# A change to a kernel

A Trainium2 kernel in Tile. Each change is traced through the code before it is run; then its result is given, and at the end why.

## The inputs

From the reference program:

~~~python
D_MODEL = 1024
BATCH = 1
SEQ = 1024
DEPTH = 2
EPS = 1e-6
ROPE_THETA = 10000.0
MASK_VALUE = -1e30
DN_HEADS = 4
DN_DK = 128
DN_DV = 128
DN_CONV = 4
DN_CHUNK = 64
SC_CHANNELS = 512
SC_CONV = 3
HG_HEADS = 4
HG_DK = 128
HG_DV = 128
HG_CHUNK = 64
SWA_PATTERNS = ((128, 1), (512, 4), (2048, 16))
SWA_HEADS = 4
SWA_DH = 128
FFN_HIDDEN = -(-8 * D_MODEL // (3 * 256)) * 256
DN_W = DN_HEADS * DN_DK
DN_VW = DN_HEADS * DN_DV
AB_SPLITS = (2 * DN_W + DN_VW, DN_VW, DN_HEADS, DN_HEADS, SC_CHANNELS, SC_CHANNELS, SC_CHANNELS)
AB_IN = sum(AB_SPLITS)
AB_OUT = DN_VW + SC_CHANNELS
HG_W = HG_HEADS * HG_DK
HG_VW = HG_HEADS * HG_DV
SWA_W = len(SWA_PATTERNS) * SWA_HEADS * SWA_DH
CD_SPLITS = (HG_W, HG_W, HG_VW, HG_VW, SWA_W, SWA_W, SWA_W)
CD_IN = sum(CD_SPLITS)
CD_OUT = HG_VW + SWA_HEADS * SWA_DH
N_EVEN = (DEPTH + 1) // 2
N_ODD = DEPTH // 2
kernel_name = 'hybrid_deltanet_shortconv_hgrn2_dilated_swa'
_drawn_inputs = setup_inputs
def setup_inputs(seed: int = 0) -> dict:
    key = jax.random.key(seed)
    keys = iter(jax.random.split(key, 24))
    f32 = jnp.float32
    def dense(shape, fan_in):
        return jax.random.normal(next(keys), shape, f32) * (fan_in ** -0.5)
    def gain(shape):
        return 1.0 + 0.02 * jax.random.normal(next(keys), shape, f32)
    x = jax.random.normal(next(keys), (BATCH, SEQ, D_MODEL), f32)
    norm_mix_g = gain((DEPTH, D_MODEL))
    norm_ffn_g = gain((DEPTH, D_MODEL))
    norm_final_g = gain((D_MODEL,))
    ab_w_in = dense((N_EVEN, D_MODEL, AB_IN), D_MODEL)
    dn_conv_w = dense((N_EVEN, DN_CONV, 2 * DN_W + DN_VW), DN_CONV)
    dn_a_log = jnp.log(jax.random.uniform(next(keys), (N_EVEN, DN_HEADS), f32, 1.0, 16.0))
    dt = jnp.exp(jax.random.uniform(next(keys), (N_EVEN, DN_HEADS), f32, math.log(1e-3), math.log(1e-1)))
    dn_dt_bias = dt + jnp.log(-jnp.expm1(-dt))
    dn_norm_g = gain((N_EVEN, DN_DV))
    sc_conv_w = dense((N_EVEN, SC_CONV, SC_CHANNELS), SC_CONV)
    ab_w_out = dense((N_EVEN, AB_OUT, D_MODEL), AB_OUT)
    cd_w_in = dense((N_ODD, D_MODEL, CD_IN), D_MODEL)
    hg_lower_bounds = 0.1 * jax.random.normal(next(keys), (N_ODD, HG_W), f32)
    hg_norm_g = gain((N_ODD, HG_DV))
    cd_w_out = dense((N_ODD, CD_OUT, D_MODEL), CD_OUT)
    ffn_w_gate = dense((DEPTH, D_MODEL, FFN_HIDDEN), D_MODEL)
    ffn_w_up = dense((DEPTH, D_MODEL, FFN_HIDDEN), D_MODEL)
    ffn_w_down = dense((DEPTH, FFN_HIDDEN, D_MODEL), FFN_HIDDEN)
    return {'x': x, 'norm_mix_g': norm_mix_g, 'norm_ffn_g': norm_ffn_g, 'norm_final_g': norm_final_g,
            'ab_w_in': ab_w_in, 'dn_conv_w': dn_conv_w, 'dn_a_log': dn_a_log, 'dn_dt_bias': dn_dt_bias,
            'dn_norm_g': dn_norm_g, 'sc_conv_w': sc_conv_w, 'ab_w_out': ab_w_out,
            'cd_w_in': cd_w_in, 'hg_lower_bounds': hg_lower_bounds, 'hg_norm_g': hg_norm_g,
            'cd_w_out': cd_w_out, 'ffn_w_gate': ffn_w_gate, 'ffn_w_up': ffn_w_up, 'ffn_w_down': ffn_w_down}
def setup_inputs(seed=0):
    import zlib
    import numpy as np
    out = dict(_drawn_inputs(seed))
    spreads = {}
    factors = {'norm_ffn_g': 3.262, 'norm_final_g': 2.998, 'dn_norm_g': 7.178, 'hg_norm_g': 8.0}
    for name, (base, spread) in spreads.items():
        noise = np.random.default_rng([zlib.crc32(name.encode()), seed]).standard_normal(out[name].shape)
        drawn = base * np.exp(spread * noise) if base else spread * noise
        out[name] = jnp.asarray(drawn.astype(out[name].dtype))
    for name, factor in factors.items():
        out[name] = (out[name] * factor).astype(out[name].dtype)
    return out
~~~

## The kernel

This version passes the check below. Parts that the changes do not touch are left out, as marked.

~~~python
from contextlib import ExitStack
import numpy as np
import concourse.bass as bass
import concourse.tile as tile
from concourse import mybir
from concourse._compat import with_exitstack
F32 = mybir.dt.float32
F32R = mybir.dt.float32r
I32 = mybir.dt.int32
AF = mybir.ActivationFunctionType
ALU = mybir.AluOpType
PSUM = bass.MemoryType.PSUM
DRAM = bass.MemoryType.DRAM
MULT, ADD, SUB, MAX, MIN = ALU.mult, ALU.add, ALU.subtract, ALU.max, ALU.min
P = 128
T_LEN = 1024
DM = 1024
KT = DM // P
NH = 2
HT = 512
# ... lines 21 to 23 left out
NF = 22
KH = KT // 2
ND = 4 * (NF // 2) * P
SB = 256
PAIRS = [(None, h) for h in range(4)] + [(p, h) for p in (1, 2, 0) for h in range(4)]
VSETS = (8, 10, 44, 46)
# ... lines 30 to 37 left out
    for layer in range(2):
        n += [("g", layer, f) for f in range(NF)] + [("u", layer, f) for f in range(NF)]
    return {k: i for i, k in enumerate(n)}
W_AT = weight_chunks()
@with_exitstack
def hybrid_trunk_kernel(ctx: ExitStack, tc: tile.TileContext, x_t, w_all, w_down, w_ba, vecs, c_f, c_i, c_rope, out):
    nc = tc.nc
    V, S, G, T = nc.vector, nc.scalar, nc.gpsimd, nc.tensor
    dma = nc.sync.dma_start
    def pool(name, side="left", space=None):
        kw = {} if space is None else {"space": space}
        if space is None:
            kw["side"] = side
        if space is not DRAM:
            kw["reuse_waits"] = "tile"
        return tc.tile_pool(name=name, bufs=1, **kw)
    hnp = ctx.enter_context(pool("hnp"))
    ring = ctx.enter_context(pool("ring", side="right"))
# ... lines 56 to 73 left out
    def psu():
        return ps.tile([P, HT], F32, tag="u", name="psu", bufs=3)
    def psm():
        return ps.tile([P, HT], F32, tag="m", name="psm", bufs=3)
    def split(hi, lo, src, eng=V):
        S.copy(hi, src)
        eng.tensor_tensor(lo, src, hi.bitcast(F32), op=SUB)
    def unit():
        return ring.tile([P, 2, DM], F32R, tag="w", name="w", bufs=4)
# ... lines 83 to 86 left out
            raw = ring.tile([P, DM], F32, tag="raw", name="raw", bufs=2)
# ... lines 88 to 94 left out
    def mm3(o, terms, first=True, last=True, late=False, **kw):
# ... lines 96 to 109 left out
    def proj(w, hn, order=range(KT), o=None, first=True, last=True, late=False):
        o = psu() if o is None else o
        mm3(o, [(w[0][:, k, :], w[1][:, k, :], hk(hn, 0, k), hk(hn, 1, k)) for k in order], first, last, late)
        return o
    def quarter(pool_=None, name="hn"):
        p, n = (hnp, 8) if pool_ is None else (pool_, 6)
        return tuple(p.tile([P, KH, HT], F32R, tag="hn", name=name + "hl"[z], bufs=n) for z in range(2))
# ... lines 117 to 119 left out
    vsum = dr.tile([4, 2, P, DM], F32, name="vsum")
    class Trunk:
# ... lines 122 to 129 left out
        def begin(self, half, src, ds=range(KT)):
# ... lines 131 to 136 left out
        def at(self, half, d):
            return self.h[half][d // KH][:, d % KH, :]
        def piece(self, half, d, eng=None, cols=ALL, n=None, alone=True):
# ... lines 140 to 153 left out
        def sums(self, half, cols=ALL, ahead=0):
# ... lines 155 to 177 left out
        def rms(self, half, cols=ALL, ahead=0):
# ... lines 179 to 198 left out
        def scale(self, half, row, pb, ks=range(KT)):
# ... lines 200 to 202 left out
        def norm(self, half, row, dg=None):
            pb = self.spread(self.rms(half) if dg is None else dg)
            hn = [quarter(), quarter()]
# ... lines 206 to 209 left out
    def splits(q, src, ks=((0, 2), (2, 4)), eng=V):
# ... lines 211 to 220 left out
    class Up:
        def __init__(self, layer, left):
# ... lines 223 to 225 left out
            self.sums_d = dr.tile([4, P, ND], F32, name=f"sd{layer}")
# ... lines 227 to 233 left out
        def raw(self, kind, f, spare=False):
            t = self.left.tile([P, DM], F32, tag="spare", name="raw", bufs=1) if spare else \
                ring.tile([P, DM], F32, tag="raw", name="raw", bufs=2)
# ... lines 237 to 242 left out
        def part(self, f, src, left, right, later=None, u=None):
# ... lines 244 to 261 left out
        def sums_late(self, a, b, s):
            G.tensor_tensor(b[:, :HT], a[:, :HT], b[:, :HT], op=SUB)
            G.tensor_tensor(a[:, HT:], a[:, HT:], s[:, :HT], op=SUB)
# ... lines 265 to 272 left out
        def prod(self, o, f, name, b, first=True, last=True, ks=range(KH), late=False):
            w = self.units[f][name]
            mm3(o, [(w[0][:, k, :], w[1][:, k, :], b[0][:, k, :], b[1][:, k, :]) for k in ks], first, last, late,
                skip_group_check=True)
        def p1(self, f, b, late=False):
            self.x[f] = psu()
            self.prod(self.x[f], f, "a11", b, late=late)
# ... lines 280 to 282 left out
        def snap(self, f):
            g = self.g1[f] = self.gate()
            S.copy(g, self.x[f])
# ... lines 286 to 294 left out
        def p5(self, f, t1, z):
            self.z[f] = z
            self.prod(z, f, "s1", t1, late=f == 2)
        def kept(self, left, name):
            if left:
                return self.scratch(name)
            return self.right.tile([P, HT], F32, tag="kr", name=name, bufs=2)
        def p6(self, f, t2):
            self.prod(self.x[f], f, "s2", t2, first=False)
            s = self.u2[f] = self.kept(f < 3, "u2")
            S.copy(s, self.x[f])
        def p7(self, f, t3):
            self.prod(self.x[f], f, "s3", t3, first=False)
        def add22(self, f):
            c = self.c22[f] = self.kept(f >= 3, "c22")
            S.copy(c, self.x[f])
            V.tensor_tensor(c, c, self.z[f], op=ADD)
        def hidden(self):
            return self.right.tile([P, HT], F32, tag="hid", name="hid", bufs=4)
        def end21(self, f, t4):
            x = self.x.pop(f)
            self.prod(x, f, "a22", t4, first=False)
            h = self.first.pop() if self.first else self.hidden()
            V.tensor_tensor(h, self.g1.pop(f), x, op=MULT)
            dma(self.hid[0, f], h)
            self.tiles[f] = [h]
        def end12(self, f, b22):
            z = self.z.pop(f)
            self.prod(z, f, "s4", b22, first=False)
            del self.units[f]
            h = self.hidden()
            V.tensor_tensor(h, self.u2.pop(f), z, op=ADD)
            S.activation(h, h, AF.Silu)
            G.tensor_tensor(h, h, self.c22.pop(f), op=MULT)
            self.late.append(lambda: dma(self.hid[1, f], h))
            self.tiles[f].append(h)
        def end(self, f, t4, b22):
            self.end21(f, t4)
            self.end12(f, b22)
            self.late.pop()()
# ... lines 335 to 340 left out
        def combine(self, f):
            g = f - NF // 2
            if g < 0:
                h0, h1 = self.tiles.pop(f)
                V.tensor_tensor(h0, h1, h0, op=SUB)
                dma(self.ts[0, f], h0)
                return
            (h0, h1), (t2, t3) = self.tiles.pop(f), self.mid.pop(f)
            V.tensor_tensor(t2, h1, t2, op=SUB)
            V.tensor_tensor(t3, h1, t3, op=SUB)
            V.tensor_tensor(h0, h0, t2, op=SUB)
# ... lines 352 to 379 stand in the diff
            self.part(f, src, left, right, todo.append, u)
            return todo[0]
        def run(self, tr, row, b11, b21, hx, close, left, right):
            E = mybir.EngineType
            with tc.manual_schedule(engines={E.PE, E.DVE, E.Activation, E.Pool}):
                b22, t3, t4 = self.turn(tr, row, b11, b21, hx, close, left, right)
            t1, t2 = self.t12
            with tc.manual_schedule(engines={E.PE, E.DVE, E.Activation, E.Pool, E.SP}):
                self.p7(2, t3)
                for f in range(3, NF - 1):
                    self.pair(f, b11, b21, b22, t1, t2, t3, t4)
                self.last_pair(b11, b21, b22, t1, t2, t3, t4, hx)
# ... lines 392 to 398 stand in the diff
            if f == 3:
                a, b, s = self.w3
                self.sums_late(a, b, s)
                self.combine(0)
# ... lines 403 to 418 left out
            if f > 3:
                self.block_load()
            s = self.sums(an, bn)
            self.end21(f - 1, t4)
# ... lines 423 to 435 stand in the diff
            self.part_c(n, bn)
            self.a = an
            self.p7(f, t3)
        def last_pair(self, b11, b21, b22, t1, t2, t3, t4, hx):
            f = NF - 1
            raws = []
            def spare():
                return self.left.tile([P, DM], F32, tag="spare", name="raw", bufs=1)
            def other():
                return self.left.tile([P, DM], F32, tag="s", name="raw", bufs=1)
            def turn():
                return ring.tile([P, DM], F32, tag="raw", name="raw", bufs=2)
# ... lines 448 to 451 left out
            def operand(p=None):
                raw, n = raws.pop(0)
                q = (p or hnp).tile([P, KH, HT], F32R, tag="hn", name="hidq", bufs=6 if p else 8)
                split(q[:, 0:n, :], q[:, 2:2 + n, :], raw)
                self.lead.append(q)
            def ask_w(raw):
                i = len(self.lead_w) * DM
                dma(raw, w_down[self.layer][0, 0][:, i:i + DM])
                self.lead_w.append(raw)
            def weight(i):
                u = unit()
                split(u[:, 0, :], u[:, 1, :], self.lead_w[i])
                self.lead_w[i] = u
            self.p1(f, b11)
            ask(0, spare())
            ask(1, other())
            self.add22(f - 1)
# ... lines 469 to 476 left out
            ask_w(spare())
            self.add11(f, g)
            self.gate11(f)
            self.end21(f - 1, t4)
# ... lines 481 to 484 left out
            self.end12(f - 1, b22)
            operand()
            ask_w(turn())
            self.late.pop()()
# ... lines 489 to 491 left out
            ask_w(spare())
# ... lines 493 to 496 left out
            self.add22(f)
# ... lines 498 to 501 left out
            x = self.bank = psu()
            for k in range(NF // 2):
                w, b = self.lead_w[k // 8], self.lead[k // 2]
                c = slice(k % 8 * P, k % 8 * P + P)
                mm3(x, [(w[:, 0, c], w[:, 1, c], b[:, k % 2, :], b[:, 2 + k % 2, :])], k == 0, k == NF // 2 - 1,
                    skip_group_check=True)
            self.end(f, t4, b22)
        def turn(self, tr, row, b11, b21, hx, close, left, right):
            def sub(eng, dst, x, y):
                eng.tensor_tensor(dst, x, y, op=SUB)
            xa = hx.tile([P, 2, DM], F32, tag="hn", name="xa", bufs=6)
            xu = hx.tile([P, 2, DM], F32R, tag="hn", name="xu", bufs=6)
            for i, kind in enumerate("gu"):
# ... lines 515 to 517 left out
            u0, g0 = (ring.tile([P, DM], F32, tag="raw", name="raw", bufs=2) for _ in range(2))
# ... lines 519 to 522 left out
            split(xu[:, 0, :], xu[:, 1, :], sa)
# ... lines 524 to 547 left out
            t1, b22 = quarter(name="t1"), quarter(name="b22")
# ... lines 549 to 629 left out
    class Local(Up):
        def __init__(self, left):
# ... lines 632 to 634 left out
            self.b12 = dr.tile([P, KH, HT], F32, name="b12")
# ... lines 636 to 677 left out
        def decay(self, f, step):
# ... lines 679 to 698 left out
            else:
                y, c = self.decays[u][1:]
                if step == 4:
                    V.tensor_tensor(c, c, y, op=SUB)
                elif step == 5:
                    S.activation(y, y, AF.Exp, scale=-1.0)
                elif step == 6:
# ... lines 706 to 713 left out
        def rope(self, f, i, half, src):
            r = (None, 4, 16)[PAIRS[f][0]]
            t = slice(half * HT, (half + 1) * HT)
            sw = self.right.tile([P, HT], F32, tag="sw", name="sw", bufs=2)
            S.copy(sw[0:64], src[64:128])
            S.copy(sw[64:128], src[0:64])
# ... lines 720 to 731 left out
        def copy22(self, f):
            c = self.c22[f] = self.right.tile([P, HT], F32, tag="c", name="c", bufs=2)
            S.copy(c, self.x[f])
        def add22(self, f):
            c = self.c22.pop(f)
            if self.turned(f):
                b = self.c22[f] = psm()
                V.tensor_tensor(b, c, self.z[f], op=ADD)
            else:
                V.tensor_tensor(c, c, self.z[f], op=ADD)
                self.silu2(f, 1, c, c)
        def rope22(self, f):
            if f in self.c22:
                self.rope(f, 1, 1, self.c22.pop(f))
            else:
                self.flush()
# ... lines 748 to 759 left out
        def end21(self, f, t4):
            self.prod(self.x[f], f, "a22", t4, first=False)
# ... lines 762 to 768 left out
        def end12(self, f, b22):
            self.prod(self.z[f], f, "s4", b22, first=False)
            del self.units[f]
# ... lines 772 to 783 left out
        def run(self, tr, row, b11, b21, hx, close, left, right):
            self.early(hx)
            E = mybir.EngineType
            engines = {E.PE, E.DVE, E.Activation, E.Pool}
            with tc.manual_schedule(engines=engines):
                b22, t3, t4 = self.turn(tr, row, b11, b21, hx, close, left, right)
            t1, t2 = self.t12
            with tc.manual_schedule(engines=engines | {E.SP}):
# ... lines 792 to 817 stand in the diff
            split(u[:, 0, :], u[:, 1, :], self.vraw[i])
            self.vu.append(u if i >= 14 else u.rearrange("p z (k e) -> p z k e", k=2))
        def rows(self, last, b11, b21, b22, t1, t2, t3, t4):
            def prod(o, i, q, j, ks=range(KH), first=False, end=False):
                t = slice(j * P, (j + 1) * P)
                mm3(o, [(q[0][:, k, t], q[1][:, k, t], self.vu[i + k // 2][:, 0, k % 2], self.vu[i + k // 2][:, 1, k % 2])
                        for k in ks], first, end, skip_group_check=True)
            def store(i, half, j, tile):
# ... lines 826 to 898 stand in the diff
                    store(3, 1, j, u2[j])
# ... lines 900 to 915 stand in the diff
            self.copy22(f - 1)
            self.decay(f - 1, 2)
            self.decay(f - 1, 3)
            if not last:
# ... lines 920 to 925 stand in the diff
            self.decay(f - 1, 4)
            self.part_b(f, self.s)
            self.sums_late(self.a, self.b, self.s)
            self.p2(f, b21, psm())
            g = self.snap(f)
            self.rope22(f - 1)
            self.decay(f - 1, 5)
            self.decay(f, 0)
            self.end21(f - 1, t4)
# ... lines 935 to 937 left out
            self.decay(f, 1)
            self.end12(f - 1, b22)
            self.p6(f, t2)
            self.rope21(f - 1)
            self.part_d(f, self.a)
            self.decay(f - 1, 6)
            if not last:
                bn = self.raw("u", n, n % 3 == 2)
            self.add12(f - 1)
            if not last:
                self.part_a(n, an)
            self.decay(f - 1, 7)
# ... lines 950 to 957 stand in the diff
                self.a, self.b = an, bn
            if f == 3:
                self.bounds()
            self.store()
            self.p7(f, t3)
        def early(self, hx):
            def sub(eng, dst, x, y):
                eng.tensor_tensor(dst, x, y, op=SUB)
            xa = hx.tile([P, 2, DM], F32, tag="hn", name="xa", bufs=6)
            xu = hx.tile([P, 2, DM], F32R, tag="hn", name="xu", bufs=6)
            u0, g0 = (ring.tile([P, DM], F32, tag="raw", name="raw", bufs=2) for _ in range(2))
            dma(g0, self.source("g", 0))
            for i, kind in enumerate("gu"):
# ... lines 971 to 978 left out
            split(xu[:, 0, :], xu[:, 1, :], sa)
# ... lines 980 to 986 left out
        def turn(self, tr, row, b11, b21, hx, close, left, right):
            def sub(eng, dst, x, y):
                eng.tensor_tensor(dst, x, y, op=SUB)
# ... lines 990 to 996 left out
            self.prod(y, 0, "a12", b21, last=False, ks=(0,))
            dg = tr.inverse(*parts)
            lows[1]()
            self.prod(y, 0, "a12", b21, first=False, ks=(1, 2, 3))
            pb = tr.spread(dg)
            tr.scale(1, row, pb, range(KH))
# ... lines 1003 to 1007 left out
            self.snaps = left("snaps")
            (a0, b0), (a1, b1) = tr.h[0], tr.h[1]
            lo, hi = slice(0, 2), slice(2, 4)
            t1, b22 = quarter(name="t1"), quarter(name="b22")
# ... lines 1012 to 1019 left out
            def high(t, src, cs=(lo, hi)):
                for c in cs:
                    S.copy(t[0][:, c, :], src[:, c, :])
# ... lines 1023 to 1027 left out
            s = self.left.tile([P, DM], F32, tag="s", name="ws", bufs=1)
            sub(G, s[:, HT:], ga[:, HT:], sa[:, :HT])
            dma(self.b12, a1)
# ... lines 1031 to 1034 left out
            tr.scale(1, row, pb, range(KH, KT))
# ... lines 1036 to 1045 left out
            high(b22, b1)
# ... lines 1047 to 1101 left out
    def down(layer, up, tr, hx, hr, src, step, after):
# ... lines 1103 to 1108 left out
            raw = ring.tile([P, DM], F32, tag="raw", name="raw", bufs=2)
# ... lines 1110 to 1115 left out
            q = p.tile([P, KH, HT], F32R, tag="hn", name="hidq", bufs=b)
# ... lines 1117 to 1120 left out
        def add(half, d, o, cols=ALL, done=True):
# ... lines 1122 to 1162 left out
        for n, (w_src, _, banks, new, then) in enumerate(products):
            ops[n + 1] = []
            ws = {} if n else dict(enumerate(up.lead_w))
            def at(t):
# ... lines 1167 to 1200 left out
    def out_proj(name, cat_d, tr, src, order, half, hp, ahead=None):
# ... lines 1202 to 1226 left out
        for d0, n in ((0, 4), (4, 2), (6, 2)) if layer and not half else ((0, 2), (2, 2), (4, 2), (6, 2)):
            late = d0 == 4 and w is not None
# ... lines 1229 to 1245 left out
    def mixer_ab(hn, rb, hp, tr, first, later, second, close, wba, steps):
# ... lines 1247 to 1261 left out
        def lead(o, half, carry=None):
# ... lines 1263 to 1269 left out
        sums = psm()
# ... lines 1271 to 1287 left out
        def terms(i, ks, wz, hz, first=False, last=False):
# ... lines 1289 to 1299 left out
        terms(1, ka, 0, 0, first=True)
        terms(1, ka, 0, 1)
        terms(1, ka, 1, 0)
        for ks in (kb[0:2], kb[2:4]):
# ... lines 1304 to 1309 left out
        os3.append(proj(wk(wvz, 0), hn[0], (0, 1), last=False))
        u, raw = later
# ... lines 1312 to 1314 left out
        proj(wk(wvz, 0), hn[0], (2,), os3[2], first=False, last=False)
        r = tr.inverse(*parts)
        proj(wk(wvz, 0), hn[0], (3, 4, 5), os3[2], first=False, last=False)
        pb = tr.spread(r)
        proj(wk(wvz, 0), hn[0], (6, 7), os3[2], first=False)
# ... lines 1320 to 1333 left out
        proj(wk(wqk, 1), hn[1], range(1, KT), early[1, 1], first=False)
# ... lines 1335 to 1337 left out
        with ExitStack() as es:
# ... lines 1339 to 1444 left out
            if True:
                ap_ = ea.enter_context(pool("apool", side="right"))
                def at(tag, shape=(HT,), bufs=2, p=ap_):
# ... lines 1448 to 1520 left out
                def step(u, i):
# ... lines 1522 to 1524 left out
                    elif k == "A" and waiting:
# ... lines 1526 to 1603 left out
            def delta(yd, xd, load_al, load_cx):
# ... lines 1605 to 1744 left out
                def levels(c):
                    fs = [(f, n, i % 2) for i, (f, n) in enumerate(
                        ((level4, c + 1), (level3, c + 2), (level2, c + 3), (level1, c + 4))) if 0 <= n < 8]
                    if fs:
# ... lines 1749 to 1757 left out
                        for _, g in gs:
# ... lines 1759 to 1789 left out
            work, left = small(), [0]
            def tick():
                left[0] -= 1
                if left[0] < 1:
                    left[0] = next(work, 1000)
            with tc.manual_schedule(engines={mybir.EngineType.PE}):
                left[0] = next(work)
                short_conv(tick)
                next(steps)
                for _ in work:
                    pass
    def mixer_cd(hn, hp, qkd, wv):
# ... lines 1802 to 1805 left out
        with ExitStack() as es:
# ... lines 1807 to 1810 left out
            def c4(ap):
                return ap.rearrange("p (c t) -> p c t", c=4)
            wp = es.enter_context(pool("swa", side="right"))
            attn = hl("attn", (4, P))
            G.memset(attn, 0.0)
# ... lines 1816 to 1824 stand in the diff
                    dma(z, qkd[None, h][i, :, half * HT:(half + 1) * HT])
                vt = hl("vt", (4, P), 2)
                dma(vt, scr_v[3, half * HT:(half + 1) * HT, h * P:(h + 1) * P].rearrange("(c p) d -> p c d", p=P))
                raws[h, half].append(vt)
            def hgrn(h, half, states):
# ... lines 1830 to 1834 left out
                def decayed(bs):
# ... lines 1836 to 1842 left out
                    V.tensor_tensor(mb[:, :, 1, :], bb[:, :, 1, :], ref, op=SUB)
                    if bs > 1:
                        V.tensor_tensor(mb[:, :, 0, :], ref, bb[:, :, 0, :], op=SUB)
# ... lines 1846 to 1852 left out
                def blocks(od, a, x):
                    for c in range(4):
                        for r in range(4):
                            z = slice(c * P + r * 32, c * P + (r + 1) * 32)
# ... lines 1857 to 1865 left out
                blocks(od[:, 0:P], kk, q)
                for i, m in enumerate(ms):
                    blocks(od[:, (i + 1) * P:(i + 2) * P], m, m)
# ... lines 1869 to 1875 left out
                for i in range(2):
                    blocks(od[:, i * P:(i + 1) * P], ms[i], ms[i])
# ... lines 1878 to 1890 left out
                for r in (0, 64):
                    for e in range(2):
                        S.copy(attn[r:r + 32, e::2, r + 32:r + 64],
                               od[r + e * 32:r + e * 32 + 32, 2 * P:2 * P + 64].rearrange("p (c t) -> p c t", c=2))
                for r in range(2):
                    S.copy(attn[0:64, r::2, 64:128],
                           od[r * 64:(r + 1) * 64, 3 * P:4 * P].rearrange("p (c t) -> p c t", c=2))
                for r in range(4):
                    z = slice(r * 32, (r + 1) * 32)
# ... lines 1900 to 1906 left out
                V.tensor_tensor(b3, b3[:, :, P - 1:P].to_broadcast([P, 4, P]), b3, op=SUB)
# ... lines 1908 to 1914 left out
                S.copy(kt, c4(o))
# ... lines 1916 to 1958 left out
            def hgrn_gates(tick):
                ws = [wload(("cd", 12 + 2 * i), ("cd", 13 + 2 * i)) for i in range(2)]
                for h in range(4):
                    for half in range(NH):
                        while done_c[0] <= 2 * h + half:
                            next(hg_chain, None)
                        oc = hl("oc")
                        dma(oc, scr_g[half, h])
                        xg = hl("xg", bufs=2)
# ... lines 1968 to 1974 stand in the diff
                def part(o, tt, ks):
                    t = slice(tt % 4 * P, tt % 4 * P + P)
                    mm3(o, [(hk(hn[tt // 4], 0, k)[:, t], hk(hn[tt // 4], 1, k)[:, t], v[k // 2][:, 0, k % 2],
                             v[k // 2][:, 1, k % 2]) for k in ks], ks[0] == 0, ks[-1] == KT - 1)
                def put(tt, o):
                    vs = tl("sw", bufs=2)
                    S.copy(vs, o)
# ... lines 1982 to 1991 stand in the diff
                if (h, p) == (1, 0):
                    with tc.issue_after(gate_store[0]):
                        return swa_qk_now(h, p)
                return swa_qk_now(h, p)
# ... lines 1996 to 2006 left out
            def values(h, p):
                vp = tl("vp", (8, P), 2)
                sv = scr_v[p][:, h * P:(h + 1) * P]
                if p == 0:
                    dma(vp, sv.rearrange("(j i) d -> i j d", i=P))
                elif p == 1:
                    s4 = sv.rearrange("(b i r) d -> i b r d", b=2, r=4)
                    v4 = vp.rearrange("i (r b) d -> i b r d", b=2)
                    for b in range(2):
                        dma(v4[:, b], s4[:, b])
                else:
                    s4 = sv.rearrange("(i j e) d -> e i j d", j=8, e=2)
                    for e in range(2):
                        for b in range(2):
                            r = (e + b) % 2 * 64
                            dma(vp[r:r + 64, b::2], s4[e][:, b::2])
                return vp
            class Attend:
                def __init__(self, h, p, q, k, vp):
                    self.h, self.p, self.q, self.k, self.vp = h, p, q, k, vp
# ... lines 2027 to 2029 left out
                def blocks(self, n):
                    a = 0
                    for j in (2 * n, 2 * n + 1):
                        m = self.tiles[j]
                        yield j, j % 4, m, slice(a, a + m * P)
                        a += m * P
                def scores(self, n):
# ... lines 2037 to 2039 left out
                    for j, jj, m, z in self.blocks(n):
# ... lines 2041 to 2048 left out
                    for j, jj, m, z in self.blocks(n):
# ... lines 2050 to 2054 left out
                def short_scores(self):
# ... lines 2056 to 2064 left out
                    for j in range(8):
                        z = slice(j * 64, (j + 1) * 64)
# ... lines 2067 to 2070 left out
                def short_flip(self, n):
# ... lines 2072 to 2074 left out
                    for i in range(2):
                        pt = self.pt[n + i] = diag[i]
                        copy, z = (V.tensor_copy if i else S.copy), o[:, i * P:(i + 1) * P]
                        with tc.high_priority(offset=200):
                            copy(pt[0:64, 0:256].rearrange("p (a t) -> p a t", t=64)[:, 0::3],
# ... lines 2080 to 2181 left out
            late, wanted, heads = [], [], []
# ... lines 2183 to 2185 left out
            def local():
                line = [None, None]
                while True:
                    nxt = None
# ... lines 2190 to 2211 left out
            def tick(cost):
                live = done_c[0] < 8, bool(wanted or heads or busy[0])
                for i in range(2):
                    credit[i] = min(credit[i] + rate[i] * cost, 3.0 if live[i] else 1.0)
                while credit[0] >= 1 and done_c[0] < 8:
                    credit[0] -= 1
                    next(hg_chain, None)
                while credit[1] >= 1 and (wanted or heads or busy[0]):
                    credit[1] -= 1
                    next(loc)
# ... lines 2222 to 2235 left out
    mes = ExitStack()
    hp = mes.enter_context(pool("mix"))
    HALVES = slice(0, HT), slice(HT, DM)
    w0, w1 = ((unit(), ring.tile([P, DM], F32, tag="raw", name="raw", bufs=2)) for _ in range(2))
# ... lines 2240 to 2247 left out
    hn = [[quarter(), quarter()] for _ in range(NH)]
# ... lines 2249 to 2252 left out
        S.activation(hi, x, AF.Copy, scale=g)
        V.scalar_tensor_tensor(lo, x, g, hi.bitcast(F32), op0=MULT, op1=SUB)
    def second(step, ds=None, r=[]):
# ... lines 2256 to 2262 left out
        elif step == 3:
            r.append(tr.inverse(*r.pop()))
        else:
            S.copy(rb[1], tr.spread(r.pop()))
    def coming(name):
        u, raw = unit(), ring.tile([P, DM], F32, tag="raw", name="raw", bufs=2)
        dma(raw, w_all[W_AT[name]])
        return u, raw
    def arrived(u, raw):
        split(u[:, 0, :], u[:, 1, :], raw)
# ... lines 2273 to 2278 left out
    ordered.enter_context(tc.manual_schedule(engines={E.PE, E.DVE, E.Activation}))
# ... lines 2280 to 2286 left out
    tr.load(0, x_t[0], range(4, KT))
    dma(cf[:, 0:P], c_f[:, 0:P])
    wraw, wba = hp.tile([P, KT, 8], F32, name="wba_raw"), hp.tile([P, KT, 32], F32, name="wba")
    dma(wraw, w_ba)
    G.memset(wba, 0.0)
    def half_arrived(w, c):
        u, raw = w
        split(u[:, 0, c], u[:, 1, c], raw[:, c])
# ... lines 2295 to 2299 left out
    first = [[w0[0], w1[0]], []]
# ... lines 2301 to 2303 left out
    ring.tile([P, 24], F32, name="pad")
# ... lines 2305 to 2307 left out
    for d in range(5, KT):
# ... lines 2309 to 2311 left out
    V.tensor_tensor(wba[:, :, 0:8], wraw, vec[:, R_MIX:R_MIX + KT, None].to_broadcast([P, KT, 8]), op=MULT)
    squares(0, range(3, KT))
    later = w1
    residual = x_t
    def finish(half, dg):
        pb = tr.spread(dg)
        for k in range(KT):
            tr.scale(half, R_FIN, pb, (k,))
            if k % 2:
                dma(out[half, k - 1:k + 1].rearrange("k p t -> p k t"), tr.h[half][k // KH][:, k % KH - 1:k % KH + 1, :])
    def gain(half, d, cols=ALL):
        h = tr.at(half, d)[:, cols]
        S.activation(h, h, AF.Copy, scale=vec[:, R_FIN + d:R_FIN + d + 1])
    def scaled(half, cols, pb, ks=((0, 2), (2, 4), (4, 6), (6, 8))):
        for a, b in ks:
            h = tr.h[half][a // KH][:, a % KH:a % KH + b - a, cols]
            V.tensor_tensor(h, h, pb[:, None, :].to_broadcast([P, b - a, pb.shape[1]]), op=MULT)
            dma(out[half, a:b, :, cols].rearrange("k p t -> p k t"), h)
    for layer in range(2):
        if layer == 0:
            ahead = [None]
            begun = out_proj("abo", cat[0][0], None, x_t[0], (4, 5, 6, 7, 0, 1, 2, 3), 0, hp, ahead)
            mixer_ab(hn, rb, hp, tr, first, later, second, es.close, wba, begun)
        else:
            with ExitStack() as fes:
                loc = Local(fes.enter_context(pool("sums")))
                b1 = hn[0]
                h1, wf = loc.run(tr, R_MIX + KT, *b1, hx, es.close, lambda n: fes.enter_context(pool(n)),
                                 lambda n: fes.enter_context(pool(n, side="right")))
            hes.close()
            mes = ExitStack()
            hp = mes.enter_context(pool("mix"))
# ... lines 2344 to 2346 left out
        row = R_FFN + layer * KT
        if layer == 0:
            ahead[0] = tr
        for half in range(NH):
# ... lines 2351 to 2356 stand in the diff
                    dg = tr.inverse(*parts)
                if half == 1 and d == 3:
                    b1 = norm_first(tr, row, dg)
        mes.close()
        hes = ExitStack()
        with ExitStack() as fes:
            hx = hes.enter_context(pool("hx"))
            up = Up(layer, fes.enter_context(pool("sums")))
            up.run(tr, row, *b1, hx, es.close, lambda n: fes.enter_context(pool(n)),
                   lambda n: fes.enter_context(pool(n, side="right")))
        es = ExitStack()
        nxt = []
        with ExitStack() as fes:
            tr = Trunk(es)
            hr = fes.enter_context(pool("hr"))
            for half in range(NH):
                tr.begin(half, None, ())
            def after(half, d, cols):
                with tc.high_priority(offset=100):
                    tr.piece(half, d, cols=cols, n=(d + half * KH) % KT, alone=half == 1)
                if layer == 0:
                    tr.save(half, d, hd[1][half])
                elif half == 1:
                    gain(half, d, cols)
            def step(q, sums=None):
                if q == 0:
                    nxt.append(tr.inverse(*sums))
                if q == 1:
                    if layer == 0:
                        nxt.append(tr.norm(0, R_MIX + KT, nxt.pop()))
                    else:
                        finish(0, nxt.pop())
            down(layer, up, tr, hx, hr, hd[2 * layer], step, after)
        hn, residual = nxt, hd[1]
    hes.close()
    es.close()
def shape_constants():
# ... lines 2394 to 2406 left out
    for n, b in enumerate(LV_SMALL):
# ... lines 2408 to 2415 left out
def laid_out(i):
    def cols(w, n):
        return w.reshape(KT, P, n, P).transpose(2, 1, 0, 3).reshape(n, P, DM)
    ab, cd = i["ab_w_in"][0], i["cd_w_in"][0]
    cd = cols(cd, 52)
    for n, m in VGROUPS:
        cd[n:n + m] = cd[n:n + m].reshape(m, P, m, KT // m, P).transpose(2, 1, 3, 0, 4).reshape(m, P, DM)
    blocks = [cols(ab[:, :2048], 16), cols(ab[:, 2056:], 12), cols(i["ab_w_out"][0], 8),
              cd, cols(i["cd_w_out"][0], 8)]
    for layer in range(2):
        blocks += [cols(i["ffn_w_gate"][layer], NF), cols(i["ffn_w_up"][layer], NF)]
    w_all = np.concatenate(blocks, axis=0)
    down = i["ffn_w_down"]
    w_down = np.ascontiguousarray(down.reshape(2, 2, NF // 2, P, 2, 4, P).transpose(0, 4, 1, 3, 5, 2, 6)).reshape(
        2, 2, 2, P, ND)
    x_t = np.ascontiguousarray(i["x"][0].reshape(NH, HT, KT, P).transpose(0, 3, 2, 1))
    w_ba = np.ascontiguousarray(ab[:, 2048:2056].reshape(KT, P, 8).transpose(1, 0, 2))
# ... lines 2433 to 2437 left out
    return [x_t, w_all, w_down, w_ba, np.ascontiguousarray(vecs)] + shape_constants()
def kernel(**inputs):
# ... lines 2440 to 2444 left out
    for i, a in enumerate(laid_out({k: np.asarray(v) for k, v in inputs.items()})):
# ... lines 2446 to 2453 left out
~~~

## The check

Each version is built for the chip and then run in the instruction-level simulator with its race detector on. The run must end, and the outputs must be finite and agree with the reference within bounds. A version can fail by a data race, a semaphore race, a deadlock, NaN or inf, wrong values, a read of memory that it has not written, or a refusal by the build. The simulator fills memory that was never written with NaN and refuses most reads of bytes that still belong to an earlier tile. Tile gives a tile its slot at its first write; tiles of one tag take their slots in the order in which the code first writes them, while other ready work may be reordered; a deadlock over slots is found when the kernel is built. The race detector takes semaphore waits and drains, with what follows from them, as order. Queue order serves between TensorE's matmuls and transposes, except in the row-tile case below; on another engine it does not order a compute instruction's write after an earlier compute instruction's read, whatever the distance. It also counts as data races, when nothing orders them, two engines on one PSUM bank and 32-partition quadrant, reads included; two matmuls from different row tiles of one tiling mode into one bank and quadrant; and two Pool instructions in which different Q7 cores both read or both write the same 16 partitions, the cores being counted from each operand's start partition. A wait on an engine's compute instruction covers its earlier compute instructions. Most reads of SBUF or PSUM bytes last written under another tensor's name are refused, padding included.

## Change 1, to the kernel above

~~~diff
--- before.py
+++ after.py
@@ -352,28 +352,20 @@
             for i, x in enumerate((t2, t3, h0)):
                 dma(self.ts[i + 1, g], x)
         def block_load(self):
-            n = self.blocks - ND // SB
-            if n < (0 if self.layer else 2 * DM // SB):
+            if self.blocks < ND // SB:
+                c = slice(self.blocks * SB, (self.blocks + 1) * SB)
                 a = self.right.tile([P, 4, SB], F32, tag="sd", name="sd", bufs=1)
-                if n < 0:
-                    c = slice(self.blocks * SB, (self.blocks + 1) * SB)
-                    dma(a, w_down[self.layer].rearrange("x y p n -> p (x y) n")[:, :, c])
-                    d = self.sums_d.rearrange("s p n -> p s n")[:, :, c]
-                else:
-                    i, c = n // (DM // SB), slice(n % (DM // SB) * SB, (n % (DM // SB) + 1) * SB)
-                    for j, at in enumerate(VSETS):
-                        dma(a[:, j], w_all[W_AT["cd", at + i]][:, c])
-                    d = vsum[:, i].rearrange("s p n -> p s n")[:, :, c]
-                self.block = d, a
+                dma(a, w_down[self.layer].rearrange("x y p n -> p (x y) n")[:, :, c])
+                self.block = c, a
                 self.blocks += 1
         def block_sums(self):
             if self.block:
-                d, a = self.block
+                c, a = self.block
                 V.tensor_tensor(a[:, 3], a[:, 2], a[:, 3], op=ADD)
                 V.tensor_tensor(a[:, 2], a[:, 0], a[:, 2], op=SUB)
                 V.tensor_tensor(a[:, 0], a[:, 3], a[:, 0], op=SUB)
                 V.tensor_tensor(a[:, 1], a[:, 1], a[:, 0], op=SUB)
-                dma(d, a)
+                dma(self.sums_d.rearrange("s p n -> p s n")[:, :, c], a)
                 self.block = None
         def prepared(self, f, src, left, right, u=None):
             todo = []
@@ -392,7 +384,6 @@
             self.combine(NF - 1)
         def pair(self, f, b11, b21, b22, t1, t2, t3, t4):
             n = f + 1
-            more = (5, 7, 9, 11) if self.layer else range(4, 16)
             self.p1(f, b11)
             self.add22(f - 1)
             an = self.raw("g", n, n % 3 == 1)
@@ -423,13 +414,13 @@
             self.part_a(n, an)
             self.sums_late(an, bn, s)
             self.end12(f - 1, b22)
-            if f in more:
+            if f in (5, 7, 9, 11):
                 self.block_sums()
             self.late.pop()()
             if f - 1 >= NF // 2:
                 self.ask(f - 1)
             self.p6(f, t2)
-            if f in more:
+            if f in (5, 7, 9, 11):
                 self.block_load()
             self.p5(f, t1, psg())
             self.part_b(n, s)
@@ -792,26 +783,18 @@
                 last = len(PAIRS) - 1
                 for f in range(3, last + 1):
                     self.pair(f, f == last, b11, b21, b22, t1, t2, t3, t4)
-                self.copy22(last)
-                self.add22(last)
-                self.end21(last, t4)
-                self.rope22(last)
-                self.v_unit()
-                self.end12(last, b22)
                 self.rows(last, b11, b21, b22, t1, t2, t3, t4)
             return [t1, b22], self.vu[14:]
+        def v_raw(self):
+            i = len(self.vraw) % 4
+            raw = ring.tile([P, DM], F32, tag="raw", name="raw", bufs=2) if i in (1, 2) else \
+                self.left.tile([P, DM], F32, tag=("spare", None, None, "s")[i], name="raw", bufs=1)
+            self.vraw.append(raw)
+            return raw
         def v_ask(self):
-            i = len(self.vraw)
-            if i < 14:
-                name, k = ("cd", 8), i % 2
-                blk = (8, 10, 0, 2, 3, 1, 46)[i // 2]
-                src = w_all[W_AT["cd", blk + k]] if blk >= 8 else vsum[blk, k]
-            elif i < 16:
-                src = w_all[W_AT["cd", 48 + i - 14]]
-            raw = self.left.tile([P, DM], F32, tag="spare", name="raw", bufs=1) if i % 3 == 0 else \
-                ring.tile([P, DM], F32, tag="raw", name="raw", bufs=2)
-            dma(raw, src)
-            self.vraw.append(raw)
+            i, k = len(self.vraw), len(self.vraw) % 2
+            blk = (8, 10, 0, 2, 3, 1, 46, 48)[i // 2]
+            dma(self.v_raw(), w_all[W_AT["cd", blk + k]] if blk >= 8 else vsum[blk, k])
         def v_unit(self):
             i = len(self.vu)
             u = unit()
@@ -826,73 +809,70 @@
                 dma(scr_v[i, half * HT + j * P:half * HT + (j + 1) * P, :], tile)
             def zt():
                 return self.right.tile([P, HT], F32, tag="z", name="z", bufs=3)
+            def nxt():
+                self.v_unit()
+                self.v_ask()
+            def back(n):
+                dma(self.v_raw().rearrange("p (k t) -> p k t", k=2), self.b12[:, 2 * n:2 * n + 2, :])
             x = [psu(), psu()]
+            self.copy22(last)
+            self.add22(last)
             for j in range(2):
                 prod(x[j], 0, b11, j, first=True)
+            self.end21(last, t4)
+            self.rope22(last)
+            self.end12(last, b22)
             self.rope21(last)
             self.add12(last)
-            self.v_ask()
-            self.v_unit()
+            nxt()
             self.rope12(last)
-            self.v_ask()
             x += [psu(), psg()]
             for j in range(2, 4):
                 prod(x[j], 0, b11, j, first=True)
-            self.v_unit()
+            nxt()
             while self.adds or self.stores:
                 self.flush()
-            self.v_ask()
             g, y = [], []
             for j in range(4):
                 y.append(psm())
                 prod(y[j], 2, b21, j, first=True, end=True)
                 g.append(zt())
                 S.copy(g[j], x[j])
-                if j > 1:
-                    self.v_unit()
-                    self.v_ask()
                 V.tensor_tensor(g[j], g[j], y[j], op=ADD)
                 store(3, 0, j, g[j])
+                if j > 1:
+                    nxt()
             u2 = []
             for n in range(2):
                 for j in range(4):
                     prod(x[j], 4, t2, j, range(2 * n, 2 * n + 2))
                 if n == 0:
-                    self.v_unit()
-                    self.v_ask()
+                    nxt()
             for j in range(4):
                 u2.append(self.scratch("u2"))
                 S.copy(u2[j], x[j])
-            self.v_unit()
-            self.v_ask()
+            nxt()
             for n in range(2):
                 for j in range(4):
                     prod(x[j], 6, t3, j, range(2 * n, 2 * n + 2))
-                self.v_unit()
-                self.v_ask()
-            def late(j):
-                c = self.right.tile([P, HT], F32, tag="c", name="c", bufs=2)
-                S.copy(c, x[j])
-                return c
+                nxt()
+                if n == 1:
+                    nxt()
             for a in (0, 2):
                 z = []
                 for j in (a, a + 1):
                     z.append(psm())
                     prod(z[-1], 8, t1, j, first=True)
-                    c = late(j)
+                    c = self.right.tile([P, HT], F32, tag="c", name="c", bufs=2)
+                    S.copy(c, x[j])
+                    if j == 0:
+                        nxt()
                     V.tensor_tensor(c, c, z[-1], op=ADD)
                     store(1, 1, j, c)
-                if a == 0:
+                if a:
+                    nxt()
                     self.v_unit()
-                    self.v_unit()
-                    self.v_ask()
-                    self.v_ask()
-                else:
-                    self.v_unit()
-                    self.v_unit()
-                    back = [ring.tile([P, DM], F32, tag="raw", name="raw", bufs=2) for _ in range(2)]
-                    for i, raw in enumerate(back):
-                        dma(raw.rearrange("p (k t) -> p k t", k=2), self.b12[:, 2 * i:2 * i + 2, :])
+                    back(0)
                 for i, j in enumerate((a, a + 1)):
                     prod(z[i], 10, b22, j, end=True)
                     V.tensor_tensor(u2[j], u2[j], z[i], op=ADD)
@@ -900,16 +880,15 @@
             for j in range(4):
                 prod(x[j], 12, t4, j, end=True)
                 if j < 2:
-                    c = slice(2 * j, 2 * j + 2)
-                    split(t1[0][:, c, :], t1[1][:, c, :], back[j].rearrange("p (k t) -> p k t", k=2))
-                if j == 1:
-                    self.v_ask()
-                    self.v_ask()
+                    self.v_unit()
+                    if j == 0:
+                        back(1)
                 c = zt()
                 S.copy(c, x[j])
                 store(1, 0, j, c)
-                if j > 1:
-                    self.v_unit()
+            for n in range(2):
+                c = slice(2 * n, 2 * n + 2)
+                split(t1[0][:, c, :], t1[1][:, c, :], self.vraw[16 + n].rearrange("p (k t) -> p k t", k=2))
         def pair(self, f, last, b11, b21, b22, t1, t2, t3, t4):
             n = f + 1
             self.p1(f, b11, True)
@@ -920,6 +899,7 @@
                 an = self.raw("g", n, n % 3 == 1)
             else:
                 self.vraw, self.vu = [], []
+                self.v_ask()
                 self.v_ask()
                 self.v_ask()
             self.add22(f - 1)
@@ -950,8 +930,9 @@
             self.store()
             self.p5(f, t1, psg())
             if last:
-                self.v_unit()
-                self.v_ask()
+                for _ in range(2):
+                    self.v_unit()
+                    self.v_ask()
             self.rope12(f - 1)
             if not last:
                 self.s = self.sums(an, bn)
@@ -1816,9 +1797,12 @@
             st, carry = hl("st", (3, P)), hl("carry", (P,))
             raws = {}
             def halves_of(w, half, tick):
-                o = proj(w, hn[half], range(KH), last=False)
-                tick(0.5)
-                return proj(w, hn[half], range(KH, KT), o, first=False)
+                o = psu()
+                for k in range(0, KT, 2):
+                    if k:
+                        tick(0.25)
+                    proj(w, hn[half], range(k, k + 2), o, first=k == 0, last=k == KT - 2)
+                return o
             def hgrn_fq(h, half):
                 raws[h, half] = [hl(n, bufs=2) for n in ("b", "kk", "q")]
                 for i, z in zip((2, 3, 1), raws[h, half]):
@@ -1968,7 +1952,7 @@
                         S.activation(xg, halves_of(wk(ws[h // 2], h % 2), half, tick), AF.Tanh, scale=0.5)
                         V.scalar_tensor_tensor(xg, xg, 1.0, oc, op0=ADD, op1=MULT)
                         gate_store[0] = dma(catd[half][h], xg).ins
-                        tick(0.5)
+                        tick(0.25)
             def swa_v(p, tick, w=()):
                 w = [*w, *wload(*(("cd", 40 + p * 4 + i) for i in range(len(w), 4)))]
                 v = [u.rearrange("p z (k e) -> p z k e", k=2) for u in w]
@@ -1982,10 +1966,10 @@
                     dma(scr_v[p, tt * P:(tt + 1) * P, :], vs)
                 for tts in ((0, 1, 2), (3,), (4,), (5, 6, 7)):
                     os_ = [psu() for _ in tts]
-                    for ks in ((range(0, 2), range(2, 4), range(4, 6), range(6, 8)) if len(tts) > 1 else (range(KT),)):
+                    for ks in (range(0, 2), range(2, 4), range(4, 6), range(6, 8)):
                         for tt, o in zip(tts, os_):
                             part(o, tt, ks)
-                        tick(0.75 if len(tts) > 1 else 1)
+                            tick(0.25)
                     for tt, o in zip(tts, os_):
                         put(tt, o)
             def swa_qk(h, p):
@@ -2351,6 +2335,24 @@
             steps = begun if half + layer == 0 else out_proj(("abo", "cdo")[layer], cat[layer][half], tr, residual[half],
                              ((4, 5, 6, 7, 0, 1, 2, 3), (0, 1, 2, 4, 5, 6, 3, 7))[layer], half, hp)
             for d, _ in enumerate(steps):
+                if layer + half == 0:
+                    if d in (0, 1):
+                        if d == 0:
+                            vp = mes.enter_context(pool("vsums"))
+                            sets = []
+                        sets.append([vp.tile([P, DM], F32, name="vs") for _ in VSETS])
+                        for t, at in zip(sets[d], VSETS):
+                            dma(t, w_all[W_AT["cd", at + d]])
+                    if d in (2, 3, 4, 5):
+                        t = sets[d // 2 - 1]
+                        if d % 2 == 0:
+                            G.tensor_tensor(t[3], t[2], t[3], op=ADD)
+                            V.tensor_tensor(t[2], t[0], t[2], op=SUB)
+                            G.tensor_tensor(t[0], t[3], t[0], op=SUB)
+                        else:
+                            G.tensor_tensor(t[1], t[1], t[0], op=SUB)
+                            for i in range(4):
+                                dma(vsum[i, d // 2 - 1], t[i])
                 if half == 1 and d == 1:
                     parts = tr.sums(0, ahead=60)
                 if half == 1 and d == 2:
~~~

### Trace

1. The hunks, in order.
   - `block_load`/`block_sums`: lose the layer-0 blocks that wrote `vsum`; they touch tag "sd" and `sums_d`.
   - `Up.pair`: `more` becomes `(5, 7, 9, 11)` in both layers.
   - `Local.run`: the tail of the last pair moves into `rows`.
   - `v_raw`/`v_ask`: staging by index mod 4 over "spare", "raw", "raw", "s".
   - `rows`: new places for `nxt`, for `back`, and for the final split into `t1`.
   - `Local.pair`: three asks at the top, two unit/ask pairs near the end.
   - `halves_of`, `hgrn_gates`, `swa_v`: finer ticks, same products.
   - Layer-0 half-0 loop: new pool "vsums", eight tiles `vs` [128, 1024] F32, sums on Pool and DVE, eight stores to `vsum`.

2. `sums_d`. ND = 4*11*128 = 5632, so ND/SB = 22 blocks. In `Up.pair`, `block_load` runs once for each `f > 3` and again at 5, 7, 9 and 11. The removed branch served n >= 0 only, so blocks 0 to 21 keep their source and destination. Layer 1 already ran on these four extra trips. The `sums_d` contents do not change.

3. Do 16 units and 18 raws come out? The last pair asks 0, 1, 2, then unit 0, ask 3, unit 1, ask 4. In `rows`, the first `nxt` gives unit 2/ask 5 and the second unit 3/ask 6. The y loop gives units 4 and 5/asks 7 and 8. The t2 stage gives 6/9 and then 7/10. The t3 stage gives 8/11, 9/12, 10/13. The `j == 0` call gives 11/14. At a = 2 come 12/15, then unit 13 and `back(0)` as raw 16. The last loop gives unit 14, raw 17, unit 15. `(8, 10, 0, 2, 3, 1, 46, 48)[i // 2]` is indexed at most at 7. The indices 16 and 17 used by the split match.

4. Does each product find its unit? Base 0 needs units 0 and 1, both made in the last pair. Base 2 needs 2 and 3, made by two calls. Bases 4 and 6 have 4-5 and 6-7. Base 8 needs 8-9 and finds 0-10. Base 10 needs 10-11; unit 11 comes at j = 0, before it. Base 12 needs 12-13, made at a = 2. All are written before first read.

5. Tag "w" has four slots, so unit i waits for reads of unit i-4. Unit 8 follows the `prod(..., 4, ...)` reads of unit 4. Unit 11 follows t3's second round, which ends unit 7. Unit 12 comes after the inner loop of a = 2, when all four j have read unit 8. Units 14 and 15 follow every base-10 product. Units 0 and 1 are made before `p7` of the last pair. The exact slot assignment inside `part` is left out and no verdict rests on it.

6. Can the raw staging tiles block? Raw i reuses the place of i-4: 0, 4, 8, 12, 16 in "spare" and 3, 7, 11, 15 in "s". The "raw" tag has two slots, so in the order 1, 2, 5, 6 each waits for the one two back. An ask runs at most three ahead of the unit, so raw i-4 has been split. Raw 17 needs raw 13, read by unit 13, already made. For n = 15, 15 % 3 = 0 puts both `an` and `bn` in "raw". The asks 1 and 2 at the top of the last pair therefore wait for `self.a` and `self.b`. Ask 1 had the first of those waits already; the remaining use of `b` visible in this pair is `sums_late`. That closes on the visible lines.

7. PSUM. `x = [psu(), psu()]` comes while `self.x[last]` is live: 1 + 2 = 3 banks, and "u" has `bufs=3`. `x[last - 1]` belongs to `rope21(f - 1)` inside the last pair. The third new `psu()` follows `rope21(last)`, and `psg()` follows `rope12(last)`. `copy22(last)` stands before `end21(last, t4)`, so the intermediate value is read before the bank is accumulated on.

8. The final split writes `t1`. Its last reads are the base-8 products at a = 2, before the last loop. Raws 16 and 17 load `b12[:, 0:2]` and `[:, 2:4]`, which are [128, 2, 512], equal to DM columns in the view.

9. `halves_of`: k = 0, 2, 4, 6 with `first=k == 0` and `last=k == 6`, one `psu` bank, one accumulation group. The ticks sum to 3*0.25 + 0.25 = 1, as before (0.5 + 0.5). In `swa_v`, `part` takes flags from `ks[0] == 0` and `ks[-1] == KT - 1`, so ranges of two work for a single tile too.

10. The new sums. With t0..t3 from `VSETS`: t3 = t2+t3, t2 = t0-t2, t0 = t3-t0, t1 = t1-t0. This is the removed block's algebra. The operands are SBUF fp32, legal on Pool and DVE, and all start at partition 0, so each Q7 core keeps its own 16 partitions, as the Trainium skill's GPSIMD page describes. Set d loads `at + d` and stores to `vsum[i, d]`. How many steps the loop yields past d = 3 is left out.

11. Where do the eight tiles live? `vp = mes.enter_context(pool("vsums"))`, and `pool` gives `bufs=1`. Each tile is `vp.tile([P, DM], F32, name="vs")`, with neither `tag=` nor `bufs=`. The default tag comes from the name, and tiles made in a loop share it. The file's habit agrees: "wba_raw" and "wba" are untagged with distinct names, `sd{layer}` carries the layer in its name, and co-live tiles such as `raw` state `tag="raw", bufs=2`. So all eight `vs` tiles have one tag with one slot of 4 KiB.

12. Run d = 0 with that slot. `dma(t, ...)` for t0 is its first write and takes the slot. t1's first write needs t0 released. t0 is released only after its last access: `V.tensor_tensor(t[2], t[0], t[2])` and `G.tensor_tensor(t[0], t[3], t[0])` at d = 2, then `G.tensor_tensor(t[1], t[1], t[0])` and t0's store at d = 3. Those need t2 and t3 loaded, whose first writes stand behind t1's in the tag's order. t1 waits for t0 and t0's readers wait for t2 and t3, a cycle. Manual order on some engines or free reordering does not matter, because the cycle is made of data and slot dependencies.

13. Could the tiles be separate all the same? They would be if each untagged call got its own tag. Then 8*4 KiB = 32 KiB are added beside "mix"; the total cannot be formed from the printed lines. The documented sharing default speaks against this reading.

14. Weighing. The V-weight pipeline, PSUM banks, tick changes and block count close. The one fault found is the slot cycle on "vs", certain on every schedule if the default tag is shared and met while the kernel is built, before any value or race. The forecast is a deadlock over slots; the doubt left is how the builder tags an untagged tile inside a comprehension.

Verdict before the run: it deadlocks (chance of passing: 36 in 100).

### Result

The version deadlocked.

~~~text
DeadlockException: Deadlock detected!
Tile raw_5122 (needed by I-5123, InstDMACopy from kernel.py::237) is waiting for a slot of tag 'spare' of pool 'sums' (bufs=1); all of that tag's slots are held by raw_4679.
Tile vs_4030 (needed by I-4034, InstDMACopy from kernel.py::2345) is waiting for a slot of tag 'vs' (without tag= or offset=, a tile's tag is its name) of pool 'vsums' (bufs=1); all of that tag's slots are held by vs_4029.
Tile raw_4834 (needed by I-4835, InstDMACopy from kernel.py::237) is waiting for a slot of tag 'raw' (without tag= or offset=, a tile's tag is its name) of pool 'ring' (bufs=2); all of that tag's slots are held by raw_4681, raw_4682.
If the tiles on a line above must be live at the same time, raise bufs= for their tag or give some of them another tag.
  line 2451, in kernel: with _tile.TileContext(nc) as tc:
~~~

## Trying a fix

Steps 11 and 12 found this: on the message's second line vs_4030 waits for the one slot of tag 'vs' in 'vsums', held by vs_4029. Each set needs four tiles live together, so `bufs=4` is supplied. The 'spare' and 'raw' waits likely only follow it.

~~~diff
--- before.py
+++ after.py
@@ -2341,5 +2341,5 @@
                             vp = mes.enter_context(pool("vsums"))
                             sets = []
-                        sets.append([vp.tile([P, DM], F32, name="vs") for _ in VSETS])
+                        sets.append([vp.tile([P, DM], F32, name="vs", bufs=len(VSETS)) for _ in VSETS])
                         for t, at in zip(sets[d], VSETS):
                             dma(t, w_all[W_AT["cd", at + d]])
~~~

Four slots hold set 0 whole, so its sums at d = 2 and stores at d = 3 can run. Set 1 takes those slots afterwards and is first needed at d = 4, so no cycle returns. The pool grows from 4 to 16 KiB per partition, half of what eight slots would take. The risks are the left-out space total and a second deadlock behind the 'spare' and 'raw' lines. Chance of passing: 77 in 100.

The patched version passed the check.

The run confirms that four slots cure the fault, and that the 'spare' and 'raw' waits did not outlive it. Both of those lines name a load at line 237, which by its number lies inside `Up.raw`, not in `v_ask`. The early asks of `v_ask` stayed as well, and passed. It does not show what the space total is, and the patched version was not run on a chip. Given up is an overlap: the set 1 loads issued at `d == 1` wait for uses of set 0 up to its stores at `d == 3`.

## Why change 1 failed

The deciding rule is the message's own: without `tag=` or `offset=`, a tile's tag is its name, and `pool` sets `bufs=1`. A comprehension that repeats one name without `tag=`, `offset=` or a `bufs=` of its own therefore makes tiles which take turns in one slot.

Before the change the four operands of a sum were planes of one tile, `a = self.right.tile([P, 4, SB], F32, tag="sd", name="sd", bufs=1)`. One slot held them all, so no operand could wait for another's release.

On a chip. The build stops while the instructions are being ordered, so no program exists and nothing reaches a chip.

The trace in hindsight. The forecast was right. Steps 11 and 12 decided it, and the message settles the doubt of step 13 about separate tags.

Step 6 reached a close that the patched version bears out, but by an incomplete list: it named `sums_late` for `b` and left out the printed `self.part_d(f, self.a)`, which follows the three asks. With 15 % 3 = 0 both `a` and `b` lie in the "raw" slots, so one of asks 1 and 2 waits for that later use. The patched version keeps the asks there and passes, so the wait ends. Steps 2 and 5 lean partly on left-out lines.

To carry over. When a change makes tiles of one name in a loop or a comprehension, check that those which must be live together have distinct names or tags, or enough `bufs`. When an ask for a shared tag moves earlier, look for every later use of the tiles that hold its slots.
